# A change to a kernel

A Trainium2 kernel in raw Bass. Each change is traced through the code before it is run; then its result is given, and at the end why.

## The inputs

From the reference program:

~~~python
D_MODEL = 1024
BATCH = 1
SEQ = 256
DEPTH = 2
CHUNK = 64
EPS = 1e-6
GM_WIDTH = 1024
GM_GROUPS = 4
GM_BLOCK = 128
MLA_HEADS = 8
MLA_NOPE = 128
MLA_ROPE = 64
MLA_VDIM = 128
MLA_QK_DIM = MLA_NOPE + MLA_ROPE
MLA_Q_RANK = 384
MLA_KV_RANK = 256
MLA_WIDTH = MLA_HEADS * MLA_VDIM
ROPE_THETA = 10000.0
Q_BLOCK = 128
LRU_WIDTH = 1280
LRU_BLOCKS = 16
LRU_BW = LRU_WIDTH // LRU_BLOCKS
LRU_C = 8.0
CONV_W = 4
IN_SIZES = (GM_WIDTH, GM_WIDTH, GM_WIDTH, MLA_Q_RANK, MLA_KV_RANK, MLA_ROPE, MLA_WIDTH,
            LRU_WIDTH, LRU_WIDTH, D_MODEL, D_MODEL, D_MODEL)
N_IN = sum(IN_SIZES)
N_A = DEPTH // 2
N_B = DEPTH - N_A
POOL_WINDOWS = (2, 4, 8, 16)
POOL_GROUP = D_MODEL // len(POOL_WINDOWS)
N_HEADS = 16
HEAD_DIM = 64
N_KV_GROUPS = 4
HEADS_PER_GROUP = N_HEADS // N_KV_GROUPS
CMP_STRIDE = 16
CMP_LEN = 2 * CMP_STRIDE
CMP_HIDDEN = 128
SLC_BLOCK = 64
N_SELECT = 16
WINDOW = 512
Q_BLOCK_2 = 64
N_BRANCH = 3
ROPE_THETA_2 = 500000.0
ROT_DIM = HEAD_DIM // 4
D_FF = 2816
def setup_inputs(seed=0):
    out = dict(first_inputs(seed))
    for name, value in second_inputs(seed + 1).items():
        if name != "x":
            out[name + "_2"] = value
    return out
def setup_inputs(seed=0):
    import zlib
    import numpy as np
    out = dict(_drawn_inputs(seed))
    spreads = {}
    factors = {'gm_ln_g': 4.464,
     'gm_ln_b': 4.127,
     'gm_bs': 3.979,
     'mla_q_norm_g': 8.0,
     'mla_kv_norm_g': 8.0,
     'lru_b_a': 42.332,
     'lru_b_x': 24.612,
     'norm_kv_2': 8.0,
     'cmp_pos_k_2': 8.0,
     'cmp_pos_v_2': 4.129,
     'ffn_conv_b_2': 4.882,
     'norm_ple_2': 8.0}
    for name, (base, spread) in spreads.items():
        noise = np.random.default_rng([zlib.crc32(name.encode()), seed]).standard_normal(out[name].shape)
        drawn = base * np.exp(spread * noise) if base else spread * noise
        out[name] = __import__('jax').numpy.asarray(drawn.astype(out[name].dtype))
    for name, factor in factors.items():
        out[name] = (out[name] * factor).astype(out[name].dtype)
    return out
~~~

## The kernel

This version passes the check below. Parts that the changes do not touch are left out, as marked.

~~~python
import math
from collections import defaultdict
from contextlib import ExitStack
import numpy as np
import concourse.bass as bass
from concourse import mybir
F32 = mybir.dt.float32
F32R = mybir.dt.float32r
I32 = mybir.dt.int32
ACT = mybir.ActivationFunctionType
ALU = mybir.AluOpType
AX = mybir.AxisListType
P = 128
D = 1024
TOK = 256
TT = TOK // P
KT = D // P
L = 2
# ... lines 19 to 49 left out
for _name, _n in (("mix", L * KT), ("scale", KT), ("kv", KT), ("ffn", L * KT), ("ple", L * KT), ("final", KT),
# ... lines 51 to 59 left out
def gate_pieces():
    out = []
    for b in range(REP // BW):
        cuts = [b * BW] + [c for c in range(P, REP, P) if b * BW < c < (b + 1) * BW] + [(b + 1) * BW]
        for r0, r1 in zip(cuts, cuts[1:]):
            for c0, c1 in zip(cuts, cuts[1:]):
                out.append((PAIRS.index((c0 // P, r0 // P)), r0 % P, r0 - b * BW, r1 - r0,
                            c0 % P, c0 - b * BW, c1 - c0, b))
    return out
def weight_slots():
    out = []
    for l in range(L):
# ... lines 72 to 74 left out
    for l in range(L):
# ... lines 76 to 86 left out
for _name, _n in (("ident", P), ("ones", P), ("swap1", P), ("swap2", P), ("cos1", TOK), ("sin1", TOK),
# ... lines 88 to 91 left out
NCONST = _at
def shape_constants():
# ... lines 94 to 96 left out
    put("ident", np.eye(P))
# ... lines 98 to 155 left out
    def value(self, key, more=0):
        return self.n[key] + more
    def given(self, key, k=1):
        self.n[key] += k
        return k
# ... lines 161 to 163 left out
    def bank(self, ring, j=0):
# ... lines 165 to 169 left out
def program(nc, slots, ins, out):
    ctx = ExitStack()
    with ctx:
        def sb(name, shape, dt=F32):
            return ctx.enter_context(nc.sbuf_tensor(name, shape, dt))
        def overlay(*plans):
            made = {}
            for number, plan in enumerate(plans):
                with ExitStack() as scope:
                    for name, shape, dt in plan:
                        t = scope.enter_context(nc.sbuf_tensor(name or f"pad{number}_{len(made)}", shape, dt))
                        made[name or f"pad{number}_{len(made)}"] = t
# ... lines 182 to 184 left out
        cst = sb("cst", [P, NCONST])
# ... lines 186 to 198 left out
        decay = sb("decay", [P, L, LT])
        dt1 = sb("dt1", [P, 4, L, LT])
        sm = sb("sm", [P, 4, 16])
        ln = sb("ln", [P, 8])
        o = overlay(
# ... lines 204 to 214 left out
            [kb(20), ("G", [P, KT, TOK], F32), ("ya_hi", [P, KT, TOK], F32R), ("ya_lo", [P, KT, TOK], F32R)],
# ... lines 216 to 219 left out
            [(None, [P, 9, TOK], F32), ("p_hi", [P, L * 2, TOK], F32R), ("p_lo", [P, L * 2, TOK], F32R), kb(3),
# ... lines 221 to 223 left out
            [("p_in", [P, L, TT, 256], F32), ("pf", [P, L * 2, TOK], F32)],
# ... lines 225 to 227 left out
            [kb(17), ("ident_r", [P, P], F32R), ("causal_r", [P, P], F32R), ("rtmp", [P, 2, TOK], F32),
             ("om", [P, 2, TT, 256], F32), ("otmp", [P, 2, 256], F32), ("Tc", [P, TT, NH, 16], F32)],
            [kb(28), ("q2", [P, KT, TOK], F32), ("kr2", [P, 4, TOK], F32), ("kz", [P, 2, 4, 2, TOK], F32),
# ... lines 231 to 237 left out
        ps = [ctx.enter_context(nc.psum_tensor(f"bank{b}", [P, 512], F32)) for b in range(8)]
        sems = {n: ctx.enter_context(nc.semaphore(n)) for n in (
            [f"raw_full{b}" for b in range(RING)] + ["hi_done", "w_split", "w_begun"]
            + [f"full{b}" for b in range(8)] + [f"free{b}" for b in range(8)]
            + ["const_in", "x_in", "rows_zero", "rows_in", "par_ready", "x_ready", "sq", "mean_sq", "rstd", "hf_ready",
# ... lines 243 to 250 left out
               "o_split", "final_ready", "nsa_zero", "masks_r", "h2_ready", "t_max", "tc_ready", "tc_exp", "tc_done", "o_ready", "pool_in", "x_tile"])}
        full, free = ([sems[f"{k}{b}"] for b in range(8)] for k in ("full", "free"))
        c = {k: cst[:, a:b] for k, (a, b) in CONST.items()}
        R, I, cqv, c_hi, c_lo, wg = o["R"], o["I"], o["cqv"], o["c_hi"], o["c_lo"], o["wg"]
# ... lines 255 to 258 left out
        G, ya_hi, ya_lo, ws, wsT, bs = (o[k] for k in ("G", "ya_hi", "ya_lo", "ws", "wsT", "bs"))
# ... lines 260 to 263 left out
        q2, kr2, kz, w1, cc, w2, ge, kcd, ang, posi = (o[k] for k in (
            "q2", "kr2", "kz", "w1", "cc", "w2", "ge", "kcd", "ang", "posi"))
        T1, T0, Tc, t1T, t0T, tcT, TcP = (o[k] for k in ("T1", "T0", "Tc", "t1T", "t0T", "tcT", "TcP"))
        nm, sums, rg, cm, pb, om, otmp, rtmp = (o[k] for k in ("nm", "sums", "rg", "cm", "pb", "om", "otmp", "rtmp"))
        ident_r, causal_r, h2_hi, h2_lo, gtT = (o[k] for k in ("ident_r", "causal_r", "h2_hi", "h2_lo", "gtT"))
        def acc(b, n=TOK):
            return ps[b][:, 0:n]
# ... lines 271 to 279 left out
        def _(sp):
            w = Walk(sp, "sp")
            def load(j, src):
                slot = w.n["S"] + j
                k, n = SLOTS[slot]
                assert list(src.shape) == [P, k, n], (slot, src.shape, k, n)
# ... lines 286 to 301 left out
            sp.dma_start(cst[:, :], ins["shape_constants"][:, 0:NCONST]).then_inc(sems["const_in"], 16)
# ... lines 303 to 305 left out
            for l in range(L):
# ... lines 307 to 385 left out
        def _(pool):
# ... lines 387 to 391 left out
            for l in range(L):
# ... lines 393 to 401 left out
            def row(first, n, src):
                pool.dma_start(rows[first % P:first % P + n, first // P, :], src).then_inc(sems["rows_in"], 16)
            for name, n, src in (("mix", L * KT, ins["norm_mix_2"].rearrange("l (t p) -> (l t) p", p=P)),
                                 ("scale", KT, ins["pool_scale_2"].rearrange("l (t p) -> (l t) p", p=P)),
                                 ("kv", KT, ins["norm_kv_2"].rearrange("(t p) -> t p", p=P)),
                                 ("ffn", L * KT, ins["norm_ffn_2"].rearrange("l (t p) -> (l t) p", p=P)),
                                 ("ple", L * KT, ins["norm_ple_2"].rearrange("l (t p) -> (l t) p", p=P)),
# ... lines 409 to 411 left out
                row(ROW2[name], n, src)
                count += 1
            for l in range(L):
                cw = ins["ffn_conv_2"][l].rearrange("j (t p) -> (j t) p", p=P)
                row(conv_row(l, 0), 4 * FT, cw[0:4 * FT, :])
                row(conv_row(l, 2), 2 * FT, cw[4 * FT:6 * FT, :])
                row(conv_row(l, 3), 2 * FT, ins["ffn_conv_b_2"][l].rearrange("(t p) -> t p", p=P))
                count += 3
            assert count == ROW_LOADS, count
            credit(pool)
            for l in range(L):
# ... lines 423 to 426 left out
                pool.wait_ge(sems["gate_zero"], w.value("gate_zero"))
                for g, t in enumerate((ins["lru_w_a"], ins["lru_w_x"])):
                    for pair, r, rb, nr, cc, cb, ncol, b in gate_pieces():
                        src = t[bass.ds(l, 1), b:b + 9:8, rb:rb + nr, cb:cb + ncol].rearrange("a h i j -> i (a h) j")
                        pool.dma_start(wg[r:r + nr, g, :, pair, cc:cc + ncol], src).then_inc(sems["gate_in"], 16)
                pool.wait_ge(sems["attn_dead"], w.taken("attn_dead"))
                for dst, key in ((lng, "gm_ln_g"), (lnb, "gm_ln_b")):
                    pool.dma_start(dst[:, :], ins[key][bass.ds(l, 1), :].rearrange("a n -> (a n)").partition_broadcast(P))\
                        .then_inc(sems["ln_in"], 16)
                pool.dma_start(ws[:, :, :], ins["gm_ws"][bass.ds(l, 1)].rearrange("a g i j -> i (a g) j"))\
                    .then_inc(sems["ws_in"], 16)
                pool.dma_start(bs[:, :, :].rearrange("p g j -> p (g j)"),
                               ins["gm_bs"][bass.ds(l, 1)].rearrange("a g j -> (a g j)").partition_broadcast(P))\
                    .then_inc(sems["ws_in"], 16)
            pool.wait_ge(sems["yc_ready"], LT * L)
            pool.dma_start(p_in[:, :, :, :], ins["p_2"].rearrange("l a (t p) n -> p l (a t) n", p=P))\
                .then_inc(sems["p_in_done"], 16)
            pool.dma_start(pool_a[:, :, :], ins["shape_constants"][:, NCONST:NCONST + 4 * 3 * P]
                           .rearrange("p (g n) -> p g n", g=4)).then_inc(sems["pool_in"], 16)
            pool.wait_ge(sems["x_ready"], KT * (1 + L))
            pool.memset(w2[:, :, :], 0.0)
            pool.memset(vcz[:, :, :], 0.0).then_inc(sems["nsa_zero"], w.given("nsa_zero"))
            pool.wait_ge(sems["nsa_zero"], w.value("nsa_zero"))
            pool.dma_start(posi[:, :], ins["positions_2"].rearrange("a n -> (a n)").partition_broadcast(P))\
                .then_inc(sems["nsa_in"], 16)
            for n, (a, b) in enumerate((("cmp_w1_k_2", "cmp_w2_k_2"), ("cmp_w1_v_2", "cmp_w2_v_2"))):
                pool.dma_start(w1[:, n, :, :], ins[a].rearrange("(k p) n -> p k n", p=P)).then_inc(sems["nsa_in"], 16)
                for half in range(2 - n):
                    pool.dma_start(w2[:, n, half * 64:half * 64 + 64], ins[b]).then_inc(sems["nsa_in"], 16)
            pool.wait_ge(sems["x_ready"], KT * (1 + L + 3))
            pool.memset(kz[:, :, :, :, :], 0.0).then_inc(sems["nsa_zero"], w.given("nsa_zero"))
        @block.tensor
        def _(pe):
            w = Walk(pe, "pe")
            def half_ready(slot, half):
                piece, b, _ = piece_of(slot, half)
                pe.wait_ge(sems["w_split"], piece + 1)
                return b
            def begun(mm):
                mm.then_inc(sems["w_begun"], w.given("w_begun"))
            def three(out_, lh, ll, rh, rl, start, stop, begins=False):
                first = pe.matmul(out_, lh, rh, start=start, stop=False)
                if begins:
                    begun(first)
                pe.matmul(out_, lh, rl, start=False, stop=False)
                return pe.matmul(out_, ll, rh, start=False, stop=stop)
            def plain(c0, width=P):
                return lambda t, k, n: t[:, k * n + c0:k * n + c0 + width]
            def features(j, job, cols, act, k0=0, start=True, stop=True, ready=None, tiles=KT,
                         only=(0, 1), last_use=True, width=P):
                slot = w.n["S"] + j
                k_tiles, n = SLOTS[slot]
                hi, lo = act
                banks = [w.bank("J", job + t) for t in range(len(cols))]
                if start:
                    for t, bank in enumerate(banks):
                        pe.wait_ge(free[bank], w.turn("J", job + t))
                parts = [(half, k, ka) for half, (ka, kb) in enumerate(halves(k_tiles)) if half in only
                         for k in range(ka, kb)]
                for half, k, ka in parts:
# ... lines 487 to 497 left out
            def queries(j, job):
                slot = w.n["S"] + j
                for half, n in ((0, 2), (1, 1)):
                    banks = [w.bank("J", job + 2 * half + t) for t in range(n)]
                    for t, bank in enumerate(banks):
                        pe.wait_ge(free[bank], w.turn("J", job + 2 * half + t))
                    b = half_ready(slot, half)
                    for k in range(3):
                        for t, bank in enumerate(banks):
                            at = (k * n + t) * P
                            mm = three(acc(bank), w_hi[b][:, at:at + P], w_lo[b][:, at:at + P],
                                       c_hi[:, k, :], c_lo[:, k, :], k == 0, k == 2, k == 0 and t == 0)
                            if k == 2:
                                mm.then_inc(sems[f"full{bank}"], 1)
            def tokens(j, job, act):
                slot = w.n["S"] + j
                k_tiles, n = SLOTS[slot]
                banks = [w.bank("J", job + t) for t in range(TT)]
                for t, bank in enumerate(banks):
                    pe.wait_ge(free[bank], w.turn("J", job + t))
                for half, (ka, kb) in enumerate(halves(k_tiles)):
                    b = half_ready(slot, half)
                    for k in range(ka, kb):
                        for t in range(TT):
                            hi, lo = (a[:, k, t * P:(t + 1) * P] for a in act)
                            cols = slice((k - ka) * n, (k - ka + 1) * n)
                            mm = three(ps[banks[t]][:, 0:n], hi, lo, w_hi[b][:, cols], w_lo[b][:, cols],
                                       k == 0, k == k_tiles - 1, k == ka and t == 0)
                            if k == k_tiles - 1:
                                mm.then_inc(sems[f"full{banks[t]}"], 1)
            def side(j=0):
                b = w.bank("K", j)
                pe.wait_ge(free[b], w.turn("K", j))
                return b
            def filled(ins, b):
                ins.then_inc(sems[f"full{b}"], 1)
                w.go("K", 1)
            def norm_sum(sq, n, takes):
                b = side()
                for t in range(n):
                    if t % (n // takes) == 0:
                        pe.wait_ge(sems["sq"], w.taken("sq"))
                    mm = pe.matmul(acc(b), c["ones"], sq[:, t, :], start=(t == 0), stop=(t == n - 1))
                filled(mm, b)
            def transposes(blocks):
                b = side()
                for n, src in enumerate(blocks):
                    mm = pe.transpose(ps[b][:, n * P:(n + 1) * P], src, c["ident"])
                filled(mm, b)
            def keys_values(j, job, act):
                slot = w.n["S"] + j
                bs_ = [half_ready(slot, half) for half in range(2)]
                hi, lo = ([t[b][:, :].rearrange("p (h n) -> p h n", h=4) for b in bs_] for t in (w_hi, w_lo))
                for t in range(4):
                    bank = w.bank("J", job + t)
                    pe.wait_ge(free[bank], w.turn("J", job + t))
                    for k in range(2):
                        mm = three(acc(bank), hi[k][:, t, 0:NOPE], lo[k][:, t, 0:NOPE],
                                   act[0][:, k, :], act[1][:, k, :], k == 0, k == 1)
                    mm.then_inc(sems[f"full{bank}"], 1)
                for t in range(TT):
                    bank = w.bank("J", job + 4 + t)
                    pe.wait_ge(free[bank], w.turn("J", job + 4 + t))
                    for k in range(2):
                        mm = three(ps[bank][:, :], act[0][:, k, t * P:(t + 1) * P], act[1][:, k, t * P:(t + 1) * P],
                                   hi[k][:, :, NOPE:2 * P], lo[k][:, :, NOPE:2 * P], k == 0, k == 1, t == TT - 1)
                    mm.then_inc(sems[f"full{bank}"], 1)
            h = (h_hi, h_lo)
            TWO = [plain(0), plain(P)]
            pe.wait_ge(sems["const_in"], 16)
            pe.wait_ge(sems["x_in"], 16)
            for u in range(KT // 2):
                transposes([tok_in[:, t, (2 * u + f) * P:(2 * u + f + 1) * P] for f in range(2) for t in range(TT)])
            pe.wait_ge(sems["rows_in"], 16 * ROW_LOADS)
            for u in range(4):
                transposes([rows[:, r, :] for r in range(2 * u, min(2 * u + 2, 7))])
            for l in range(L):
                norm_sum(G, KT, KT if l else 2)
# ... lines 576 to 584 left out
                for job, t0, n in ((6, 0, 3), (7, 3, 2)):
                    b = w.bank("J", job)
                    pe.wait_ge(free[b], w.turn("J", job))
                    pe.wait_ge(sems["cq_raw"], w.taken("cq_raw", n))
                    for t in range(n):
                        mm = pe.matmul(acc(b), c["ones"], m[:, t0 + t, :], start=(t == 0), stop=(t == n - 1))
# ... lines 591 to 593 left out
                for t in range(LT):
                    rep, o_ = t // 5, t % 5
                    near = [(n, i_) for n, (oo, i_) in enumerate(PAIRS) if oo == o_]
                    for g in range(2):
                        b = side()
                        for n, (pair, i_) in enumerate(near):
                            mm = pe.matmul(acc(b), wg[:, g, rep, pair, :], xc[:, 5 * rep + i_, :],
                                           start=(n == 0), stop=(n == len(near) - 1))
                        filled(mm, b)
                b = side()
                pe.wait_ge(free[w.bank("J", 5)], w.turn("J", 5) + 1)
                filled(pe.matmul(acc(b), c["swap1"], kr[:, :], start=True, stop=True), b)
# ... lines 606 to 609 left out
                for j in range(4):
                    b = side()
                    pe.wait_ge(free[w.bank("J", 3 * j + 2)], w.turn("J", 3 * j + 2) + 1)
                    filled(pe.matmul(acc(b), c["swap1"], qr[:, j, :], start=True, stop=True), b)
# ... lines 614 to 621 left out
                for j in range(4):
                    b = side()
# ... lines 624 to 628 left out
                    filled(mm, b)
                for j in range(2):
                    b = side()
# ... lines 632 to 636 left out
                    filled(mm, b)
# ... lines 638 to 649 left out
                def pv(j, behind):
                    pe.wait_ge(free[w.bank("K", -behind)], w.turn("K", -behind) + 1)
                    for n in range(2):
                        hd = 2 * j + n
                        b = side()
# ... lines 655 to 659 left out
                        filled(mm, b)
# ... lines 661 to 683 left out
                for t in range(KT):
                    b = side()
# ... lines 686 to 688 left out
                    filled(mm, b)
# ... lines 690 to 695 left out
                square("gc", h)
                w.go("yc_ready", LT)
                for i in range(2):
                    for j in range(2):
                        ready = None if j else "yc_ready"
                        features(2 * j, 2 * j, TWO, (yc_hi, yc_lo), stop=False, ready=ready, tiles=LT)
                        features(2 * j + 1, 2 * j, TWO, (yc_hi, yc_lo), k0=5, start=False, ready=ready, tiles=LT)
                    w.go("S", 4), w.go("J", 4)
                w.go("m_ready", KT)
                if l == L - 1:
                    pe.wait_ge(sems["p_in_done"], 16)
                    for n in range(L):
                        transposes([p_in[:, n, t, f * P:(f + 1) * P] for f in range(2) for t in range(TT)])
                square("out", h, "m_ready")
                norm_sum(G, KT, KT)
            w.go("f_ready", 2)
            def ple_product(l):
                pe.wait_ge(sems["p_ready2"], l + 1)
                bs_ = [half_ready(w.n["S"], half) for half in range(2)]
                for u in range(KT // 2):
                    bank = w.bank("J", u)
                    pe.wait_ge(free[bank], w.turn("J", u))
                    for t in (2 * u, 2 * u + 1):
                        cols = slice(t * P, (t + 1) * P)
                        for k in range(2):
                            mm = three(ps[bank][:, (t % 2) * TOK:(t % 2 + 1) * TOK], w_hi[bs_[k]][:, cols], w_lo[bs_[k]][:, cols],
                                       p_hi[:, 2 * l + k, :], p_lo[:, 2 * l + k, :], k == 0, k == 1, t == KT - 1)
                    mm.then_inc(sems[f"full{bank}"], 1)
                w.go("S", 1), w.go("J", 4)
            norm_sum(G, KT, KT)
            ple_product(0)
            w.go("h_ready", KT)
            def pooled(g):
                b = half_ready(w.n["S"], g // 2)
                bank = w.bank("J", g)
                pe.wait_ge(free[bank], w.turn("J", g))
                for t in range(TT):
                    for k in range(2):
                        pe.wait_ge(sems["h_ready"], w.value("h_ready", 2 * g + k + 1 - KT))
                        cols = slice((2 * (g % 2) + k) * SW, (2 * (g % 2) + k + 1) * SW)
                        tok = slice(t * P, (t + 1) * P)
                        mm = three(ps[bank][:, t * SW:(t + 1) * SW], h_hi[:, 2 * g + k, tok], h_lo[:, 2 * g + k, tok],
                                   w_hi[b][:, cols], w_lo[b][:, cols], k == 0, k == 1, g % 2 == 0 and t == 0 and k == 0)
                mm.then_inc(sems[f"full{bank}"], 1)
            for g in range(4):
                pooled(g)
            w.go("S", 1), w.go("J", 4)
            pe.wait_ge(sems["pool_in"], 16)
            for g in range(4):
                bank = w.bank("J", g)
                pe.wait_ge(free[bank], w.turn("J", g))
                for f in range(2):
                    feats = slice((2 * g + f) * P, (2 * g + f + 1) * P)
                    pe.matmul(ps[bank][:, f * TOK:(f + 1) * TOK], pt[:, 0, feats], pool_a[:, g, 0:TOK], start=True, stop=False)
                    mm = pe.matmul(ps[bank][:, f * TOK + P:(f + 1) * TOK], pt[:, 1, feats], pool_a[:, g, TOK:3 * P],
                                   start=False, stop=True)
                mm.then_inc(sems[f"full{bank}"], 1)
            w.go("J", 4)
            def ffn(l):
                norm_sum(G, KT, 4 if l else KT)
                if l:
                    ple_product(1)
                w.go("h_ready", KT)
                for i in range(FT // 2):
                    features(0, 0, TWO, h, ready="h_ready")
                    features(1, 2, TWO, h)
                    w.go("S", 2), w.go("J", 4)
                w.go("f_ready", FT)
                for i in range(2):
                    for j in range(2):
                        for k, n in enumerate((8, 8, 6)):
                            features(3 * j + k, 2 * j, TWO, (y2_hi, y2_lo), k0=8 * k, start=k == 0, stop=k == 2,
                                     ready=None if j else "f_ready", tiles=FT)
                    w.go("S", 6), w.go("J", 4)
                norm_sum(G, KT, KT)
                w.go("h_ready", KT)
                square("ple", h, "h_ready")
            ffn(0)
            k0 = w.n["K"]
            def job(name):
                assert w.n["K"] == k0 + NSA_AT[name], name
                return side()
            def emptied(name):
                n = k0 + NSA_AT[name]
                pe.wait_ge(free[n % 4 + 4], n // 4 + 2)
            pe.wait_ge(sems["nsa_in"], 96)
            b = job("bias")
            for n in range(2):
                for k in range(16):
# ... lines 785 to 787 left out
            filled(mm, b)
            norm_sum(G, KT, KT)
# ... lines 790 to 793 left out
            b = job("hidden")
# ... lines 795 to 798 left out
            filled(mm, b)
            for u in range(2):
                b = job(f"keys{u}")
                for f in range(2):
                    pe.wait_ge(free[w.bank("J", 4 + 2 * u + f)], w.turn("J", 4 + 2 * u + f) + 1)
                    mm = pe.matmul(ps[b][:, f * TOK:(f + 1) * TOK], c["swap2"], kr2[:, 2 * u + f, :], start=True, stop=True)
                filled(mm, b)
            for j in (4, 5):
                tokens(j, 2 * j, h)
            w.go("S", 6), w.go("J", 12)
            h2 = (h2_hi, h2_lo)
            pe.wait_ge(sems["h2_ready"], KT)
            features(0, 0, [plain(0, 48)], h2, width=48)
            gate_job = w.n["J"]
            w.go("S", 1), w.go("J", 1)
            pe.wait_ge(sems["ge_ready"], w.taken("ge_ready"))
            b = job("kc")
            filled(pe.matmul(ps[b][:, 0:60], w2[:, 0, :], ge[:, 2, :], start=True, stop=True), b)
            b = job("vc")
            for g in range(NG):
                mm = pe.matmul(ps[b][0:NCMP, g * HD:(g + 1) * HD], ge[:, 3, g * NCMP:(g + 1) * NCMP], w2[:, 1, 0:HD],
                               start=True, stop=True)
            filled(mm, b)
            def query(g):
                features(g, 2 * g, TWO, h2)
            def swap(g):
                b = job(f"swap{g}")
                for f in range(2):
                    pe.wait_ge(free[w.bank("J", 2 * g + f)], w.turn("J", 2 * g + f) + 1)
                    mm = pe.matmul(ps[b][:, f * TOK:(f + 1) * TOK], c["swap2"], q2[:, 2 * g + f, :], start=True, stop=True)
                filled(mm, b)
            def scores2(g):
                pe.wait_ge(sems["q2_ready"], g + 1)
                for n in range(4):
                    b = job(f"S{g}.{n}")
                    pe.matmul(ps[b][:, :], q2[:, 2 * g + n // 2, P:TOK],
                              kz[:, n % 2, g, :, :].rearrange("p a k -> p (a k)"), start=True, stop=False)
                    filled(pe.matmul(ps[b][:, :].rearrange("p (a k) -> p a k", a=2)[:, :, P:TOK], ident_r[:, :],
                                     causal_r[:, :].unsqueeze(1).to_broadcast([P, 2, P]), start=False, stop=True), b)
                for u in range(2):
                    b = job(f"S{g}.{4 + u}")
                    pe.matmul(ps[b][:, :].rearrange("p (a k) -> p a k", a=4), ident_r[:, :],
                              causal_r[:, :].unsqueeze(1).to_broadcast([P, 4, P]), start=True, stop=False)
                    for n in range(2):
                        mm = pe.matmul(ps[b][:, n * TOK:(n + 1) * TOK].rearrange("p (a k) -> p a k", a=2),
                                       q2[:, 2 * g + u, 0:P], kz[:, n, g, :, 0:P], start=False, stop=n == 1)
                    filled(mm, b)
            def turn2(g):
                r = g % 2
                for n in range(4):
                    b = job(f"X{g}.{n}")
                    emptied(f"S{g}.{n}")
                    transposes_at(b, [T1[:, r, n, a, k * P:(k + 1) * P] for a in range(2) for k in range(TT)])
                for u in range(2):
                    b = job(f"X{g}.{4 + u}")
                    emptied(f"S{g}.{4 + u}")
                    transposes_at(b, [T0[:, r, 2 * u + n, a, :] for n in range(2) for a in range(2)])
            def transposes_at(b, blocks):
                for n, src in enumerate(blocks):
                    mm = pe.transpose(ps[b][:, n * P:(n + 1) * P], src, c["ident"])
                filled(mm, b)
            def values2(g):
                for qt, jobs in ((1, range(4)), (0, range(4, 6))):
                    b = job(f"V{g}.{qt}")
                    for n in jobs:
                        emptied(f"X{g}.{n}")
                    for n in range(4):
                        for a in range(2):
                            o_ = ps[b][:, (a * 4 + n) * HD:(a * 4 + n + 1) * HD]
                            for k in range(qt + 1):
                                pt = t0T[:, n, a, :] if qt == 0 else t1T[:, n, 2 * a + k, :]
                                mm = pe.matmul(o_, pt, vsw[:, k, a, g * HD:(g + 1) * HD], start=k == 0, stop=k == qt)
                    filled(mm, b)
            def combine2(g):
                b = job(f"C{g}")
                pe.wait_ge(sems["o_ready"], 2 * g + 2)
                for u in range(2):
                    pe.matmul(ps[b][:, u * TOK:(u + 1) * TOK], vcz[:, g, u * P:(u + 1) * P], tcT[:, g, :],
                              start=True, stop=False)
                    for qt in range(TT):
                        mm = pe.matmul(ps[b][:, u * TOK + qt * P:u * TOK + (qt + 1) * P],
                                       om[:, g % 2, qt, u * P:(u + 1) * P], c["ident"], start=False, stop=qt == 1)
                filled(mm, b)
# ... lines 882 to 897 left out
            b = job("gates")
            pe.wait_ge(free[gate_job % 4], gate_job // 4 + 2)
            for t in range(TT):
                mm = pe.transpose(ps[b][:, 48 * t:48 * t + 48], gtT[0:48, t * P:(t + 1) * P], c["ident"][0:48, 0:48])
            filled(mm, b)
            b = job("kc_swap")
            emptied("kc")
            filled(pe.matmul(ps[b][:, 0:60], c["swap2"], kcd[:, 0:60], start=True, stop=True), b)
# ... lines 906 to 916 left out
            b = job("cs")
            pe.wait_ge(sems["vc_ready"], w.taken("vc_ready"))
            pe.wait_ge(sems["q2_ready"], 4)
            for qt in range(TT):
                for t in range(KT):
                    at = (qt * NH + 2 * t) * 16
                    mm = pe.matmul(ps[b][:, at:at + 32].rearrange("p (a k) -> p a k", a=2), q2[:, t, qt * P:(qt + 1) * P],
                                   kcz[:, :, t // 2, :], start=True, stop=True)
            filled(mm, b)
# ... lines 926 to 930 left out
            for i in range(2):
                transposes_at(job(f"ct{i}"), [TcP[:, qt, 4 * g:4 * g + 4, :].rearrange("p n k -> p (n k)")
# ... lines 933 to 950 left out
            norm_sum(G, KT, KT)
# ... lines 952 to 956 left out
        def _(act):
# ... lines 958 to 970 left out
            def first_of(ring, j, dst, func, bias=0.0, scale=1.0):
                b = w.bank(ring, j)
                act.wait_ge(full[b], w.turn(ring, j))
                act.activation(dst, acc(b), func, bias=bias, scale=scale)\
                    .then_inc(sems["act_part"], w.given("act_part"))
            def square(t, src):
                act.activation(G[:, t, :], src[:, t, :], ACT.Square).then_inc(sems["sq"], w.given("sq"))
            def norm(src, parts=KT, squares_ready=False, at=0):
                if not squares_ready:
                    for n in range(parts):
                        act.wait_ge(sems["x_ready"], w.taken("x_ready", KT // parts))
                        part = slice(n * KT // parts, (n + 1) * KT // parts)
                        act.activation(G[:, part, :], src[:, part, :], ACT.Square).then_inc(sems["sq"], w.given("sq"))
                b = w.bank("K", at)
                act.wait_ge(full[b], w.turn("K", at))
                act.activation(rs[:, :], acc(b), ACT.Sqrt, bias=c["eps"], scale=1.0 / D)\
# ... lines 987 to 1008 left out
            for l in range(L):
# ... lines 1010 to 1022 left out
                job = 0
                for j, nt in enumerate((2, 1, 2)):
                    for n in range(2):
                        hi(j, n)
                    for n in range(nt):
                        b = w.bank("J", job)
                        act.wait_ge(full[b], w.turn("J", job))
                        act.activation(m[:, job, :], acc(b), ACT.Square).then_inc(sems["cq_raw"], w.given("cq_raw"))
                        evac("J", job, cqv[:, job, :])
                        job += 1
# ... lines 1033 to 1038 left out
                for k, n in enumerate((QR, KVR)):
                    b = w.bank("J", 6 + k)
                    act.wait_ge(full[b], w.turn("J", 6 + k))
                    act.activation(hf[:, k, :], acc(b), ACT.Sqrt, bias=c["eps"], scale=1.0 / n)\
# ... lines 1043 to 1046 left out
                for t in range(LT):
                    for g, (dst, name) in enumerate(((R, "ba"), (I, "bx"))):
                        b = w.bank("K", 2 * t + g)
                        act.wait_ge(full[b], w.turn("K", 2 * t + g))
                        ins_ = act.activation(dst[:, t, :], acc(b), ACT.Sigmoid, bias=vec(l, name, t))
# ... lines 1052 to 1134 left out
                def gate(label, tile0):
                    for i in range(2):
                        for j in range(2):
                            for n in range(2):
                                hi(j, n)
                                evac("J", 2 * j + n, G[:, dyn(i, 4, 2 * j + n), :], ACT.Sigmoid)
# ... lines 1141 to 1177 left out
                if l == L - 1:
                    for n in range(L):
# ... lines 1180 to 1184 left out
                for i in range(2):
                    for j in range(2):
                        for n in range(2):
# ... lines 1188 to 1191 left out
                            act.activation(G[:, t, :], acc(b), ACT.Square).then_inc(sems["sq"], w.given("sq"))
# ... lines 1193 to 1219 left out
            w.go("x_ready", KT)
            def squares(i, j):
                for n in range(2):
                    act.wait_ge(free[w.bank("J", 2 * j + n)], w.turn("J", 2 * j + n) + 1)
                    t = dyn(i, 4, 2 * j + n)
                    act.activation(G[:, t, :], x[:, t, :], ACT.Square).then_inc(sems["sq"], w.given("sq"))
            def ffn(l):
# ... lines 1227 to 1256 left out
                w.go("x_ready", KT)
# ... lines 1258 to 1260 left out
                def ple(i, ahead):
                    for j in range(2):
                        for n in range(2):
                            if ahead:
                                hi(j, n)
                            evac("J", 2 * j + n, G[:, dyn(i, 4, 2 * j + n), :], ACT.Sigmoid)
                    w.go("S", 2), w.go("J", 4)
                for i in range(2):
                    ple(i, l + 1 < L or i == 0)
# ... lines 1270 to 1275 left out
            act.copy(ident_r[:, :], c["ident"])
            act.copy(causal_r[:, :], c["causal1"][:, P:TOK]).then_inc(sems["masks_r"], 1)
# ... lines 1278 to 1317 left out
            act.wait_ge(sems["nsa_zero"], 1)
# ... lines 1319 to 1322 left out
            def query(i):
                for n in range(2):
                    hi(i, n)
                    evac("J", 2 * i + n, q2[:, 2 * i + n, :], scale=SCALE2)
# ... lines 1327 to 1371 left out
            for u in range(KT // 2):
                act.wait_ge(free[w.bank("J", u)], w.turn("J", u) + 1)
                act.activation(G[:, 2 * u:2 * u + 2, :], x[:, 2 * u:2 * u + 2, :], ACT.Square)\
                    .then_inc(sems["sq"], w.given("sq"))
            w.go("S", 4), w.go("J", 4)
            w.go("K", len(NSA_JOBS))
            w.go("x_ready", KT)
# ... lines 1379 to 1382 left out
        def _(dve):
# ... lines 1384 to 1423 left out
            dve.drain().then_inc(sems["x_ready"], w.given("x_ready", KT))
# ... lines 1425 to 1494 left out
            for l in range(L):
                norm_h(x, lambda t: vec(l, "pre", t))
                for i in range(5):
# ... lines 1498 to 1514 left out
                    for n in range(2):
# ... lines 1516 to 1518 left out
                        dve.tensor_tensor(zc[:, t, :], zc[:, t, :], acc(b).rearrange("p (a n) -> p a n", a=1),
# ... lines 1520 to 1540 left out
                def rotate(t, k, first=False):
# ... lines 1542 to 1545 left out
                    ins_ = dve.tensor_tensor(hf[:, k % 2, :], acc(b), c["sin1"], ALU.mult)
# ... lines 1547 to 1571 left out
                for j in range(4):
                    b = w.bank("K", j)
                    dve.wait_ge(full[b], w.turn("K", j))
                    ins_ = dve.scalar_tensor_tensor(S1[:, 2 * j:2 * j + 2, :],
                                                    ps[b][:, :].rearrange("p (a n) -> p a n", a=2), attn_scale,
                                                    c["mask1"].unsqueeze(1).to_broadcast([P, 2, TOK]), ALU.mult, ALU.add)
                    ins_.then_inc(free[w.bank("K", j)], 1)
                for j in range(2):
                    b = w.bank("K", 4 + j)
                    dve.wait_ge(full[b], w.turn("K", 4 + j))
                    ins_ = dve.scalar_tensor_tensor(S0[:, 4 * j:4 * j + 4, :],
                                                    ps[b][:, :].rearrange("p (a n) -> p a n", a=4), attn_scale,
                                                    c["mask0"].unsqueeze(1).to_broadcast([P, 4, P]), ALU.mult, ALU.add)
# ... lines 1585 to 1594 left out
                for S, col, n in ((S0, 8, P), (S1, 0, TOK)):
# ... lines 1596 to 1599 left out
                    dve.tensor_tensor(S[:, :, :], S[:, :, :],
                                             sm[:, 3, col:col + 8].unsqueeze(2).to_broadcast([P, 8, n]), ALU.mult)\
                                                 .then_inc(sems["p_ready"], w.given("p_ready"))
                for i in range(2):
                    for j in range(2):
                        for n in range(2):
# ... lines 1606 to 1609 left out
                            dve.tensor_tensor(zb[:, t, :], zb[:, t, :],
                                                      acc(b).rearrange("p (a n) -> p a n", a=1), ALU.mult)\
# ... lines 1612 to 1620 left out
                def yb_tile(k, t):
# ... lines 1622 to 1625 left out
                    dve.tensor_tensor(hf[:, t % 2, :], acc(b), zb[:, t, :], ALU.mult)\
# ... lines 1627 to 1662 left out
                for i in range(4):
# ... lines 1664 to 1669 left out
                    for n in range(2):
# ... lines 1671 to 1673 left out
                        dve.tensor_tensor(m[:, t, :], m[:, t, :], acc(b).rearrange("p (a n) -> p a n", a=1),
# ... lines 1675 to 1691 left out
                def ya_tile(t):
# ... lines 1693 to 1695 left out
                    ins_ = dve.tensor_tensor(hf[:, t % 2, :].rearrange("p (a n) -> p a n", a=2),
                                             acc(b).rearrange("p (a n) -> p a n", a=2),
                                             bs[:, t * GM_GROUPS // KT, :].unsqueeze(1).to_broadcast([P, 2, P]), ALU.add)
# ... lines 1699 to 1722 left out
                def three_d(b):
                    return acc(b).rearrange("p (a n) -> p a n", a=1)
                def set_merged(i, k):
# ... lines 1726 to 1728 left out
                    dve.tensor_tensor(m[:, t, :], G[:, t, :], three_d(b), ALU.mult).then_inc(free[w.bank("J", k)], 1)
                def add_merged(i, k, j=None):
# ... lines 1731 to 1734 left out
                    dve.tensor_tensor(hf[:, k % 2:k % 2 + 1, :], G[:, t, :], three_d(b), ALU.mult)\
# ... lines 1736 to 1759 left out
                if l == L - 1:
                    for n in range(L):
# ... lines 1762 to 1768 left out
                    for n in range(L):
# ... lines 1770 to 1777 left out
                for t in range(KT):
                    dve.wait_ge(sems["x_ready"], w.value("x_ready"))
# ... lines 1780 to 1782 left out
                    dve.tensor_tensor(x[:, t, :], x[:, t, :], hf[:, t % 2, :], ALU.add)\
                        .then_inc(sems["x_ready"], w.given("x_ready"))
# ... lines 1785 to 1804 left out
            dve.drain().then_inc(sems["x_ready"], w.given("x_ready", KT))
            def add_x(label, slots):
                for i in range(2):
                    for j in range(2):
                        for s in range(slots - 1):
                            lo(slots * j + s, 0), lo(slots * j + s, 1)
                        for n in range(2):
# ... lines 1812 to 1814 left out
                            dve.tensor_tensor(x[:, t, :], x[:, t, :], acc(b).rearrange("p (a n) -> p a n", a=1),
# ... lines 1816 to 1818 left out
                dve.drain().then_inc(sems["x_ready"], w.given("x_ready", KT))
            def ffn(l):
# ... lines 1821 to 1855 left out
                def ple(i, ahead):
                    for j in range(2):
                        if ahead:
                            lo(j, 0), lo(j, 1)
                        for n in range(2):
                            dve.wait_ge(free[w.bank("J", 2 * j + n)], w.turn("J", 2 * j + n) + 1)
                            t = dyn(i, 4, 2 * j + n)
                            dve.tensor_tensor(m[:, t, :], G[:, t, :], m[:, t, :], ALU.mult)\
                                .then_inc(sems["dve_step"], w.given("dve_step"))
                            dve.wait_ge(sems["dve_step"], w.value("dve_step"))
                            dve.tensor_tensor(x[:, t, :], x[:, t, :], m[:, t, :], ALU.add)\
                                .then_inc(sems["x_ready"], w.given("x_ready"))
                    w.go("S", 2), w.go("J", 4)
                for i in range(2):
                    ple(i, l + 1 < L or i == 0)
# ... lines 1871 to 1886 left out
            dve.tensor_scalar(ang[:, 0, :], ang[:, 0, :], cst[:, CONST["freq"][0]:CONST["freq"][0] + 1], None, ALU.mult)\
# ... lines 1888 to 1897 left out
            for bits in (5, 16):
                parts.append(math.floor(rest * 2.0 ** bits) / 2.0 ** bits)
                rest -= parts[-1]
            parts.append(rest)
# ... lines 1902 to 1921 left out
            dve.tensor_scalar(sin2[:, :], sin2[:, :], cst[:, CONST["freq"][0] + 1:CONST["freq"][0] + 2], None, ALU.mult)\
                .then_inc(sems["dve_step"], w.given("dve_step"))
            dve.wait_ge(sems["dve_step"], w.value("dve_step"))
            dve.memset(TcP[:, :, :, :], 0.0)
            mix = lambda t: col(ROW2["mix"] + KT + t)
            lo(1, 0), lo(1, 1)
            h_tiles(x, mix, h2_lo, "h2_ready", h2_hi, range(4))
            lo(2, 0), lo(2, 1)
            dve.wait_ge(sems["h2_ready"], w.value("h2_ready"))
            h_tiles(x, mix, h2_lo, "h2_ready", h2_hi, range(4, 8))
            lo(3, 0), lo(3, 1)
            b = w.bank("K", at("hidden"))
            dve.wait_ge(full[b], w.turn("K", at("hidden")))
            for n in range(2):
                ins_ = dve.tensor_scalar(ge[:, n, :], ps[b][:, 64 * n:64 * n + 60], pb[:, n:n + 1], None, ALU.add)
            ins_.then_inc(free[w.bank("K", at("hidden"))], 1)
            dve.wait_ge(free[w.bank("K", at("hidden"))], w.turn("K", at("hidden")) + 1)
            settle(dve.tensor_tensor(ge[:, 2:4, :], ge[:, 0:2, :], ge[:, 0:2, :], ALU.mult))
            settle(dve.tensor_scalar(ge[:, 2:4, :], ge[:, 2:4, :], 0.044715, 1.0, ALU.mult, ALU.add))
            dve.tensor_tensor(ge[:, 2:4, :], ge[:, 2:4, :], ge[:, 0:2, :], ALU.mult)\
                .then_inc(sems["gelu_ask"], w.given("gelu_ask"))
            def rotate2(name, t, two=2):
                b = w.bank("K", at(name))
                dve.wait_ge(full[b], w.turn("K", at(name)))
                cos_, sin_ = (v[:, :].unsqueeze(1).to_broadcast([P, 2, TOK]) for v in (cos2, sin2))
                dve.tensor_tensor(rtmp[:, :, :], ps[b][:, :].rearrange("p (a n) -> p a n", a=2), sin_, ALU.mult)\
                    .then_inc(free[w.bank("K", at(name))], 1)
                settle(dve.tensor_tensor(t, t, cos_, ALU.mult))
                dve.wait_ge(free[w.bank("K", at(name))], w.turn("K", at(name)) + 1)
                return dve.tensor_tensor(t, t, rtmp[:, :, :], ALU.add)
            dve.wait_ge(sems["nsa_zero"], 2)
            for u in range(2):
                settle(rotate2(f"keys{u}", kr2[:, 2 * u:2 * u + 2, :]))
                for n in range(2):
                    for par_ in range(2):
                        ins_ = dve.tensor_copy(kz[64 * par_:64 * par_ + 64, par_, n:4:2, u, :],
                                               kr2[64 * n:64 * n + 64, 2 * u:2 * u + 2, :])
            ins_.then_inc(sems["k2_ready"], w.given("k2_ready"))
            dve.wait_ge(sems["gelu_done"], w.taken("gelu_done"))
            settle(dve.tensor_scalar(ge[:, 2:4, :], ge[:, 2:4, :], 1.0, 0.5, ALU.add, ALU.mult))
            dve.tensor_tensor(ge[:, 2:4, :], ge[:, 2:4, :], ge[:, 0:2, :], ALU.mult)\
                .then_inc(sems["ge_ready"], w.given("ge_ready"))
            for j in (4, 5):
                lo(j, 0), lo(j, 1)
            w.go("S", 6), w.go("J", 12)
            lo(0, 0), lo(0, 1)
            w.go("S", 1), w.go("J", 1)
            dve.memset(kcz[:, :, :, :], 0.0)
            b = w.bank("K", at("gates"))
            dve.wait_ge(full[b], w.turn("K", at("gates")))
            dve.tensor_copy(gt[:, :, :].rearrange("p t n -> p (t n)"), ps[b][:, 0:96])\
                .then_inc(free[w.bank("K", at("gates"))], 1)
            ends = slice(31, TOK, 16)
            e_cos, e_sin = (t_[:, ends].unsqueeze(1).to_broadcast([P, NG, NCMP]) for t_ in (cos2, sin2))
            kc3 = kcd[:, 0:60].rearrange("p (g n) -> p g n", g=NG)
            kt3 = rtmp[:, 0, 0:60].rearrange("p (g n) -> p g n", g=NG)
            b = w.bank("K", at("kc_swap"))
            dve.wait_ge(full[b], w.turn("K", at("kc_swap")))
            dve.tensor_tensor(kt3, acc(b, 60).rearrange("p (g n) -> p g n", g=NG), e_sin, ALU.mult)\
                .then_inc(free[w.bank("K", at("kc_swap"))], 1)
            dve.wait_ge(free[w.bank("K", at("kc_swap"))], w.turn("K", at("kc_swap")) + 1)
            settle(dve.tensor_tensor(kc3, kc3, e_cos, ALU.mult))
            settle(dve.tensor_tensor(kc3, kc3, kt3, ALU.add))
            for par_ in range(2):
                half = slice(64 * par_, 64 * par_ + 64)
                ins_ = dve.tensor_copy(kcz[half, par_, :, 0:NCMP], kcd[half, 0:60].rearrange("p (g n) -> p g n", g=NG))
            ins_.then_inc(sems["vc_ready"], w.given("vc_ready"))
            def rope(g):
                rotate2(f"swap{g}", q2[:, 2 * g:2 * g + 2, :]).then_inc(sems["q2_ready"], w.given("q2_ready"))
# ... lines 1991 to 2016 left out
            def weigh2(g):
                r = g % 2
                for qt in (1, 0):
# ... lines 2020 to 2022 left out
                    dve.tensor_tensor(otmp[:, :, :].rearrange("p a (n d) -> p a n d", n=4),
                                      ps[b][:, :].rearrange("p (a n d) -> p a n d", a=2, n=4),
                                      rg[:, r, 8 * qt:8 * qt + 8].rearrange("p (n a) -> p a n", a=2).unsqueeze(3)
                                      .to_broadcast([P, 2, 4, HD]), ALU.mult).then_inc(free[w.bank("K", at(f"V{g}.{qt}"))], 1)
# ... lines 2027 to 2038 left out
            two_masks = [cst[:, CONST[k][0]:CONST[k][0] + 32].rearrange("p (t k) -> p t k", t=2).unsqueeze(2)
                         .to_broadcast([P, TT, NH, 16]) for k in ("cmo0", "cmp0")]
# ... lines 2041 to 2058 left out
            dve.tensor_tensor(tc32, tc32, cm[:, :].unsqueeze(2).to_broadcast([P, 32, 16]), ALU.subtract)\
# ... lines 2060 to 2069 left out
            dve.tensor_tensor(TcP[:, :, :, 0:16].rearrange("p t h k -> p (t h) k"), tc32,
                              cm[:, :].unsqueeze(2).to_broadcast([P, 32, 16]), ALU.mult).then_inc(sems["tc_done"], 1)
# ... lines 2072 to 2098 left out
            dve.drain().then_inc(sems["x_ready"], w.given("x_ready", KT))
# ... lines 2100 to 2129 left out
~~~

## The check

Each version is built for the chip and then run in the instruction-level simulator with its race detector on. The run must end, and the outputs must be finite and agree with the reference within bounds. A version can fail by a data race, a semaphore race, a deadlock, NaN or inf, wrong values, a read of memory that it has not written, or a refusal by the build. The simulator fills memory that was never written with NaN and refuses most reads of bytes that still belong to an earlier tile.

## Change 1, to the kernel above

~~~diff
--- before.py
+++ after.py
@@ -453,8 +453,6 @@
                 pool.dma_start(w1[:, n, :, :], ins[a].rearrange("(k p) n -> p k n", p=P)).then_inc(sems["nsa_in"], 16)
                 for half in range(2 - n):
                     pool.dma_start(w2[:, n, half * 64:half * 64 + 64], ins[b]).then_inc(sems["nsa_in"], 16)
-            pool.wait_ge(sems["x_ready"], KT * (1 + L + 3))
-            pool.memset(kz[:, :, :, :, :], 0.0).then_inc(sems["nsa_zero"], w.given("nsa_zero"))
         @block.tensor
         def _(pe):
             w = Walk(pe, "pe")
@@ -829,19 +827,27 @@
                 filled(mm, b)
             def scores2(g):
                 pe.wait_ge(sems["q2_ready"], g + 1)
-                for n in range(4):
-                    b = job(f"S{g}.{n}")
-                    pe.matmul(ps[b][:, :], q2[:, 2 * g + n // 2, P:TOK],
-                              kz[:, n % 2, g, :, :].rearrange("p a k -> p (a k)"), start=True, stop=False)
-                    filled(pe.matmul(ps[b][:, :].rearrange("p (a k) -> p a k", a=2)[:, :, P:TOK], ident_r[:, :],
-                                     causal_r[:, :].unsqueeze(1).to_broadcast([P, 2, P]), start=False, stop=True), b)
+                causal2 = causal_r[:, :].unsqueeze(1)
+                for u in range(2):
+                    t = 2 * g + u
+                    bs_ = []
+                    for n in range(2):
+                        row = slice(64 * n, 64 * n + 64)
+                        bs_.append(side(n))
+                        pe.matmul(ps[bs_[n]][:, :], q2[row, t, P:TOK],
+                                  kz[row, n, g, :, :].rearrange("p a k -> p (a k)"), start=True, stop=False)
+                    for n in range(2):
+                        assert job(f"S{g}.{2 * u + n}") == bs_[n]
+                        filled(pe.matmul(ps[bs_[n]][:, :].rearrange("p (a k) -> p a k", a=2)[:, :, P:TOK], ident_r[:, :],
+                                         causal2.to_broadcast([P, 2, P]), start=False, stop=True), bs_[n])
                 for u in range(2):
                     b = job(f"S{g}.{4 + u}")
                     pe.matmul(ps[b][:, :].rearrange("p (a k) -> p a k", a=4), ident_r[:, :],
-                              causal_r[:, :].unsqueeze(1).to_broadcast([P, 4, P]), start=True, stop=False)
-                    for n in range(2):
+                              causal2.to_broadcast([P, 4, P]), start=True, stop=False)
+                    for n in range(2):
+                        row = slice(64 * n, 64 * n + 64)
                         mm = pe.matmul(ps[b][:, n * TOK:(n + 1) * TOK].rearrange("p (a k) -> p a k", a=2),
-                                       q2[:, 2 * g + u, 0:P], kz[:, n, g, :, 0:P], start=False, stop=n == 1)
+                                       q2[row, 2 * g + u, 0:P], kz[row, n, g, :, 0:P], start=False, stop=n == 1)
                     filled(mm, b)
             def turn2(g):
                 r = g % 2
@@ -1949,7 +1955,7 @@
                 settle(dve.tensor_tensor(t, t, cos_, ALU.mult))
                 dve.wait_ge(free[w.bank("K", at(name))], w.turn("K", at(name)) + 1)
                 return dve.tensor_tensor(t, t, rtmp[:, :, :], ALU.add)
-            dve.wait_ge(sems["nsa_zero"], 2)
+            dve.wait_ge(sems["nsa_zero"], 1)
             for u in range(2):
                 settle(rotate2(f"keys{u}", kr2[:, 2 * u:2 * u + 2, :]))
                 for n in range(2):
~~~

### Trace

1. The hunks in diff order.
 - Pool: the wait `x_ready >= KT*(1+L+3)` and the memset of `kz`, with the second `nsa_zero` increment, are removed.
 - PE `scores2`, first part: the `q2` x `kz` products contract 64 partitions instead of 128. Two banks are taken with `side(0)` and `side(1)`, both products are issued, then the two mask products.
 - PE `scores2`, second part: jobs `S{g}.4` and `S{g}.5` also contract 64 partitions per product, with two products in one bank `b`.
 - DVE: `nsa_zero >= 2` becomes `>= 1` before the copies into `kz`.

2. Does any read still touch the part of `kz` that is no longer zeroed? The copies write `kz[64*par_:64*par_+64, par_, n:4:2, u, :]`.
 - With par_=0, partitions 0..63 of plane 0 are written: n=0 gives groups 0 and 2, n=1 gives groups 1 and 3, for u=0 and 1.
 - With par_=1, partitions 64..127 of plane 1 are written for the same groups.
 - The reads are `kz[row, n, g, :, :]` with `row = slice(64*n, 64*n+64)`. n=0 reads plane 0 on 0..63 and n=1 reads plane 1 on 64..127.
 Every byte read is one that was copied. The old zeros multiplied the other head's rows of `q2`, and those rows are now absent from the contraction, so the sum is the same.

3. What else did the removed Pool wait protect? `kz` is 2*4*2*256*4 = 16384 bytes per partition in an overlay.
 - The Pool wait was for `x_ready` = 8*6 = 48. The printed increments of that semaphore are DVE's own, through `w.given("x_ready")` and drains.
 - DVE writes `kz` after `ffn(0)`, after the `h2` tiles and after `settle(rotate2("keys..."))`, so it stands at or beyond the point that Pool learned of through DVE. Dependencies on PE and ACT carried by those increments are already behind DVE.
 The full overlay lines are left out, but the moved ordering loses nothing visible.

4. Are the `nsa_zero` counts consistent? Pool now gives one increment. ACT has `act.wait_ge(sems["nsa_zero"], 1)`, Pool's own wait is on value 1, and DVE now waits for 1. No printed wait for 2 remains, so no engine is stranded there.

5. Is PE still ordered after the `kz` copies? `scores2(g)` begins with `pe.wait_ge(sems["q2_ready"], g + 1)`. DVE gives that in `rope(g)`, later in its stream than the copies, which also carry `k2_ready`. `rotate2` waits on `settle` and on the free semaphore before its final add, so the copies have been passed by completed DVE work.

6. First part, g=0, u=0. Take K job number q at `S0.0`.
 - `side(0)` waits for bank 4+q%4 and `side(1)` for the next one. The two banks differ.
 - `job("S0.0")` calls `side()` at q, returns `bs_[0]`, and `filled` moves K by one. `job("S0.1")` then has q+1 and returns `bs_[1]`. Both assertions hold.
 - u=1 takes q+2 and q+3. For g=3 the last trip has t=7, inside the 8 tiles of `q2`.

7. Can the early `side(1)` deadlock? It needs the evacuation of job q+1-4 = q-3, which has already been filled. A cycle would need the consumer of q-3 to wait for q first. The DVE and ACT consumers of these jobs are left out; the ring's job order gives no such case in the printed lines.

8. Are the new operands legal? `q2[row, t, P:TOK]` is [64,128] and `kz[row, n, g, :, :]` flattened is [64,512]. Both start at partition 0 or both at 64, so lhsT and rhs share the row position. The output is [128,512] fp32, one 2 KiB bank. Legal sizes.

9. Now row tiles. By the Trainium skill's TensorE page, operands starting at different row groups land in distinct tiles of the array and run concurrently, with starts about 4 ns apart. In the first part the products on rows 0..63 and 64..127 go to `bs_[0]` and `bs_[1]`, separate banks. The following mask products use `ident_r` on all 128 rows. They come after both half-row products, each in its own bank. No pair of disjoint row tiles shares a bank there.

10. Second part, g=0, u=0, job `S0.4`, one bank b:
 - `pe.matmul(ps[b] ..., ident_r, causal2 ..., start=True)` covers all 512 columns on 128 rows.
 - n=0: `q2[0:64, 0, 0:P]` with `kz[0:64, 0, 0, :, 0:P]` goes to `ps[b][:, 0:256]`.
 - n=1: `q2[64:128, 0, 0:P]` with `kz[64:128, 1, 0, :, 0:P]` goes to `ps[b][:, 256:512]`.
 Does anything separate n=0 from n=1? There is no wait and no full-row matmul between them, and both outputs span all four quadrants of bank b. Disjoint columns do not help: the Trainium skill's PSUM page says two TensorE writes from different row tiles of one tiling mode into one bank and quadrant collide, raising an error at four or more fp32 columns per matmul, and that software must keep them apart. Here each writes 256 columns. Program order of completion does not prevent the streams from overlapping.

11. Was this pair present before? Previously both products contracted partitions 0..127, so they used the same full row range and could not run as separate row tiles. The exposure is new. It recurs at `S{g}.4` and `S{g}.5` for every g, eight jobs in all.

12. Accumulation flags in the same place: the mask product sets all written bits of the bank, the later products have `start=False` and add, so values would be right in isolation. Job order and `filled` are unchanged.

13. Weighing. Zeroing, semaphores, bank numbering and operand shapes all hold. What stands out is the pair in step 10: two row tiles, rows 0..63 and 64..127, writing one PSUM bank with nothing between them. The forecast is a PSUM bank conflict at `S0.4`. The remaining doubt is whether the race check distinguishes row tiles within the one PE queue; if it does not, the version would pass.

Verdict before the run: it fails with a data race (chance of passing: 35 in 100).

### Result

The version failed with a data race.

~~~text
PsumBankConflict: PSUM bank conflict (core 0): PE WRITE(bank4) and the earlier PE WRITE(bank4) both use PSUM bank 4, partitions 0-31, and nothing orders them: the earlier instruction is PE instruction #8781 and engine PE is only synchronized with PE instructions through #8774. PSUM collision: two Tensor Engine matmuls from different row tiles (stationary operands at SBUF partitions 0 and 64, tiling mode 64x128) write the same PSUM bank quadrant (partitions 0-127 and 0-127) without ordering. The PE array runs different row tiles of one tiling mode concurrently; on trn2 this is NRT error 1004 (PSUM_COLLISION) at 4 or more fp32 columns per matmul and silently wrong sums at 1-2 columns.
Prior Instruction I-11310 :  PE Matmult out=[dt.float32@bank4_set:[[512, 128], [1, 256]]] in=[dt.float32@kz_set:[[4096, 64], [256, 2], [1, 128]], dt.float32@q2_set:[[2048, 64], [1, 128]]] start_tensor_calc=False stop_tensor_calc=False tile_size=(64, 128) tile_position=(0, 0) 
Current Instruction I-11311 :  PE Matmult out=[dt.float32@bank4_set+256:[[512, 128], [1, 256]]] in=[dt.float32@kz_set+264192:[[4096, 64], [256, 2], [1, 128]], dt.float32@q2_set+131072:[[2048, 64], [1, 128]]] start_tensor_calc=False stop_tensor_calc=True tile_size=(64, 128) tile_position=(64, 0)  update:S[full4]++1
~~~

## Trying a fix

Step 10 found it: instructions I-11310 (tile_position (0, 0)) and I-11311 ((64, 0)) are its n=0 and n=1 products at `S0.4`, both in bank4. A completion wait between them is needed; it keeps the half-row contractions and the bank layout that left-out consumers likely read.

~~~diff
--- before.py
+++ after.py
@@ -249,5 +249,5 @@
                "sg_ready", "u_f", "u_hi_done", "u_ready", "hn_ready", "cc_ready", "hid_ready", "gelu_ask", "gelu_done",
                "ge_ready", "kc_ready", "vc_ready", "k2_ready", "q2_ready", "t_ready", "t_exp", "t_done", "o_hi_done",
-               "o_split", "final_ready", "nsa_zero", "masks_r", "h2_ready", "t_max", "tc_ready", "tc_exp", "tc_done", "o_ready", "pool_in", "x_tile"])}
+               "o_split", "final_ready", "nsa_zero", "masks_r", "h2_ready", "t_max", "tc_ready", "tc_exp", "tc_done", "o_ready", "pool_in", "x_tile", "row_tile"])}
         full, free = ([sems[f"{k}{b}"] for b in range(8)] for k in ("full", "free"))
         c = {k: cst[:, a:b] for k, (a, b) in CONST.items()}
@@ -849,4 +849,7 @@
                         mm = pe.matmul(ps[b][:, n * TOK:(n + 1) * TOK].rearrange("p (a k) -> p a k", a=2),
                                        q2[row, 2 * g + u, 0:P], kz[row, n, g, :, 0:P], start=False, stop=n == 1)
+                        if n == 0:
+                            mm.then_inc(sems["row_tile"], w.given("row_tile"))
+                            pe.wait_ge(sems["row_tile"], w.value("row_tile"))
                     filled(mm, b)
             def turn2(g):
~~~

The rows 0..63 product raises `row_tile` on completion, and PE waits for that count before issuing the rows 64..127 product, so the pair is ordered in all eight jobs. Each increment precedes its own wait, so no cycle arises. The new risks are one more semaphore and a left-out rule in `Walk`; both look small. A later fault hidden behind `S0.4`, for instance in the overlay, remains possible but unlikely. Chance of passing: 88 in 100.

The patched version passed the check.

The pass confirms that ordering the two products is enough for the check; the patched version was not run on a chip. The patch cures the fault: the completion wait stands between each pair in all eight jobs. It gives up the overlap of the two row tiles there and keeps the half-row contractions, the removal of the memset and the first loop. The words before the patch that a completion wait "is needed" are too strong: a PSUM bank for each row tile, or the contraction over all 128 partitions with its zeros, would also avoid this conflict. That left-out consumers read the old bank layout is a guess, marked as likely.

## Why change 1 failed

The deciding rule stands in the message and in the Trainium skill's PSUM page: TensorE writes from different row tiles of one tiling mode into one bank and quadrant need ordering, whatever their columns. Before the change both products contracted all 128 partitions, so they were not separate row tiles. The page measured error 1004 at 4 or more columns. A chip would be exposed to harm with these 256 columns; this kernel on a chip is not run.

The trace in hindsight. The forecast was right. Steps 10 and 11 decided it and hold. The first result settles step 13's doubt: the check does tell row tiles apart within the one PE queue. Step 7's view of the early `side(1)` rests on left-out consumers, and step 3 on left-out overlay lines. The patched version keeps both of those changes and passed, so the check met no deadlock and no race from them in any group.

To carry over. When a matmul's contraction is cut to part of the rows, check whether matmuls from different row tiles of one tiling mode write the same PSUM bank and quadrant with nothing ordering them; disjoint columns do not separate them.
